# A change to a kernel

A Trainium2 kernel in raw Bass. Each change is traced through the code before it is run; then its result is given, and at the end why.

## The inputs

From the reference program:

~~~python
D_MODEL = 1024
BATCH = 1
SEQ = 512
DEPTH = 2
DEC_BATCH = 8
DEC_SEQ = 8
PAST_LEN = 512
PAGE_SIZE = 128
N_MIXERS = 2
N_FOX_LAYERS = (DEPTH + 1) // 2
N_MLSTM_LAYERS = DEPTH // 2
FOX_HEADS = 16
FOX_HEAD_DIM = D_MODEL // FOX_HEADS
FOX_Q_BLOCK = 128
FOX_IN = 3 * D_MODEL + FOX_HEADS
MLSTM_HEADS = 8
MLSTM_DV = D_MODEL // MLSTM_HEADS
MLSTM_DK = MLSTM_DV // 2
MLSTM_CHUNK = 64
MLSTM_IN = 2 * MLSTM_HEADS * MLSTM_DK + 2 * D_MODEL + 2 * MLSTM_HEADS
MOE_GROUPS = 4
MOE_EXPERTS_PER_GROUP = 8
MOE_EXPERTS = MOE_GROUPS * MOE_EXPERTS_PER_GROUP
MOE_TOP_K = 2
MOE_HIDDEN = 256
RMS_EPS = 1e-6
F32 = jnp.float32
kernel_name = 'hybrid_fox_mlstm_hmoe_step'
~~~

The reference program's inputs, by name, type and shape:

~~~text
x_prompt: float32 [1, 512, 1024]
x_sample: float32 [8, 8, 1024]
cache_k: float32 [1, 40, 128, 16, 64]
cache_v: float32 [1, 40, 128, 16, 64]
cache_logf: float32 [1, 40, 128, 16]
page_table: int32 [8, 4]
state_C: float32 [1, 8, 8, 64, 128]
state_n: float32 [1, 8, 8, 64]
state_m: float32 [1, 8, 8]
norm_mix: float32 [2, 1024]
norm_ffn: float32 [2, 1024]
norm_final: float32 [1024]
fox_w_in: float32 [1, 1024, 3088]
fox_b_f: float32 [1, 16]
fox_w_out: float32 [1, 1024, 1024]
mlstm_w_in: float32 [1, 1024, 3088]
mlstm_b_i: float32 [1, 8]
mlstm_b_f: float32 [1, 8]
mlstm_head_norm: float32 [1, 8, 128]
mlstm_w_out: float32 [1, 1024, 1024]
moe_w_group: float32 [2, 1024, 4]
moe_b_group: float32 [2, 4]
moe_w_router: float32 [2, 1024, 32]
moe_b_router: float32 [2, 32]
moe_w_gate: float32 [2, 32, 1024, 256]
moe_w_up: float32 [2, 32, 1024, 256]
moe_w_down: float32 [2, 32, 256, 1024]
~~~

## The kernel

This version passes the check below. Parts that the changes do not touch are left out, as marked.

~~~python
from contextlib import ExitStack
import numpy as np
import concourse.bass as bass
from concourse import mybir
F32 = mybir.dt.float32
I32 = mybir.dt.int32
U32 = mybir.dt.uint32
ALU = mybir.AluOpType
ACT = mybir.ActivationFunctionType
AX = mybir.AxisListType.X
P = 128
D = 1024
KC = D // P
PROMPT, SB, SS = 512, 8, 8
SAMP = SB * SS
NT = PROMPT // P + 1
TOK = PROMPT + SAMP
ROWS = [P] * (NT - 1) + [SAMP]
FH, FD = 16, 64
PAIRS = FH // 2
# ... lines 21 to 37 left out
CONSTS = [("ident", P), ("fold4", FH), ("neg_causal", P), ("neg_causal_t", P), ("before", P), ("ones", PAST + SS),
# ... lines 39 to 47 left out
FOX = [("qT", PAIRS * TOK), ("kT", PAIRS * TOK), ("v", NT * D), ("kpg", NPAGE * D), ("vpg", NPAGE * D),
       ("dbias", 2 * (PAST + SAMP)), ("qbd", SB * PAIRS * 32), ("kS", PAIRS * SAMP), ("negS", SAMP),
       ("sc", 6 * PROMPT), ("spread", PROMPT), ("tri", 4 * TRI[NT - 1])]
# ... lines 51 to 54 left out
def constants():
    c = {n: np.zeros((P, w), np.float32) for n, w in CONSTS}
    i, r = np.arange(P)[:, None], np.arange(P)[None, :]
    c["ident"][:] = i == r
# ... lines 59 to 81 left out
class Chain:
    def __init__(self, eng, sem, base=0):
        self.eng, self.sem, self.base, self.n = eng, sem, base, 0
    def step(self, ins):
        self.n += 1
        return ins.then_inc(self.sem, 1)
    def wait(self):
        self.eng.wait_ge(self.sem, self.base + self.n)
    def __call__(self, ins):
        self.step(ins)
        self.wait()
def trunk(nc, i, o):
    with ExitStack() as ctx:
        def lasting(name):
            return ctx.enter_context(nc.semaphore(name))
        phases = []
        sets = [[lasting(f"set{n}_{k}") for k in range(SET)] for n in range(2)]
        taken = []
        def sem(name):
            while len(taken) <= len(phases):
                taken.append([])
            taken[len(phases)].append(name)
            return sets[len(phases) % 2][len(taken[len(phases)]) - 1]
        def sb(name, shape, dt=F32, where=ctx):
            return where.enter_context(nc.sbuf_tensor(name, shape, dt))
        ps = ctx.enter_context(nc.psum_tensor("ps", [P, 8, 512], F32))
        psf = ps[:].rearrange("p b n -> p (b n)")
# ... lines 109 to 114 stand in the diff
        cst = sb("cst", [P, CW])
        x = sb("x", [P, NT, D])
        rows = sb("rows", [P, NT, D])
        turned = sb("turned", [P, KC, TOK])
        gains = sb("gains", [P, 4, KC])
        sq = sb("sq", [P, NT])
        ms = sb("ms", [P, NT])
        rstd = sb("rstd", [P, NT])
        half = sb("half", [P, 1])
        small_m = sb("small_m", [MH, 2 + SB])
        bi, bf_m, m0T = small_m[:, 0:1], small_m[:, 1:2], small_m[:, 2:2 + SB]
        share = [sb(f"share{j}", [P, NT]) for j in range(2)]
        def const(name, p=P):
            at, w = OFFSET[name]
            return cst[0:p, at:at + w]
        ident = const("ident")
        passed = lasting("passed")
        def alone(eng):
            eng.sem_inc(passed, 1)
        back_in = [[lasting(f"back_in{layer}_{n}") for n in range(NT)] for layer in range(2)]
        out_in, x_again = [lasting(f"out_in{c}") for c in range(KC)], lasting("x_again")
        W0_AT = 2 * 8 * D - SB * NPAGE
        back = []
        gl_in, last_gain = lasting("gl_in"), []
        BEGUN = ((0, 1), (0, 2))
        def project_tile(pe, layer, w, n, chunks):
            for c in chunks:
                pe.wait_ge(out_in[c], 16 * (layer + 1))
                for half in range(2):
                    pe.matmul(ps[:, 2 * n + half, :], turned[:, c, n * P:(n + 1) * P], w[:, c, half * 512:half * 512 + 512],
                              start=(c == 0), stop=False)
        def idle_products(pe, count, bank):
            for _ in range(count):
                pe.matmul(ps[:, bank, :], ident, const("ones")[:, 0:512], start=True, stop=True)
# ... lines 149 to 165 left out
        def fox():
# ... lines 167 to 172 left out
            qT = part("qT").rearrange("p (c t) -> p c t", c=PAIRS)
            kT = part("kT").rearrange("p (c t) -> p c t", c=PAIRS)
# ... lines 175 to 188 left out
        def fox_project(pages, arena, qT, kT, v, tri):
# ... lines 190 to 218 left out
            halves = turned[:].rearrange("p c (u t) -> p c u t", u=2)
# ... lines 220 to 276 left out
            def load_gain(eng, layer, k, landed):
                g = i["norm_ffn" if k else "norm_mix"]
                eng.dma_start(gains[:, 2 * layer + k, :], g[layer, :].rearrange("(p c) -> p c", c=KC)).then_inc(landed, 16)
# ... lines 280 to 355 left out
            def weight_sums(eng, ch, unit, before_third=None):
                B, (T1, T2, T4) = operands(unit)
                pieces = [slice(0, KH)] if before_third is None else [slice(c, c + 1) for c in range(KH)]
                for out, left, right in ((T1, B[0][1], B[0][0]), (T2, B[1][1], T1), (T4, B[1][0], T2), (B[0][1], B[1][1], B[0][1])):
                    if out is T2 or out is T4:
                        ch.wait()
                    if out is B[0][1] and before_third is not None:
                        eng.wait_ge(before_third, 1)
                    for c in pieces:
                        ch.step(eng.tensor_tensor(out[:, c], left[:, c], right[:, c], ALU.subtract))
                ch.wait()
            def keys(pe, g):
# ... lines 368 to 370 left out
                for c in range(KC):
                    for half in range(2):
                        mm = pe.matmul(ps[:, 2 * (g % 3) + half, 0:HT], wblk[:, g // 4, c, (g % 4) * P:(g % 4 + 1) * P],
                                       turned[:, c, half * HT:(half + 1) * HT], start=(c == 0), stop=(c == KC - 1))
                mm.then_inc(k_done, 1)
            def flip(pe, at):
# ... lines 377 to 381 left out
                for c in range(KC):
                    mm = pe.transpose(ps2[:, 1 + at % 3, c * P:c * P + r], rows[0:r, n, c:D:KC], ident[0:r, 0:r])
                mm.then_inc(flipped, 1)
            def gates_half(pe, half):
                for c in range(KC):
                    g = c % GTILES
                    mm = pe.matmul(ps[g * GW:(g + 1) * GW, 6 + half, 0:HT], wf[:, c, :], turned[:, c, half * HT:(half + 1) * HT],
# ... lines 389 to 397 left out
            def first_half(pe, half):
                for c in range(KC):
                    mm = pe.matmul(ps[:, half, 0:HT], wblk[:, 0, c, 0:P], turned[:, c, half * HT:(half + 1) * HT],
# ... lines 401 to 403 left out
            def turn_past(pe, b):
                if b >= 2:
                    pe.wait_ge(past_kept, b - 1)
                for g in range(NPAGE):
                    mm = pe.transpose(ps[0:FH, 6 + b % 2, g * P:(g + 1) * P], lf_pages[:, b * NPAGE + g, :], ident)
                mm.then_inc(past_turned, 1)
            def turn_keys(pe, n):
# ... lines 411 to 413 left out
                for p in range(PAIRS):
                    mm = pe.transpose(ps2[0:r, 2 + n % 2, p * P:(p + 1) * P], kT[:, p, n * P:n * P + r], ident)
# ... lines 416 to 427 left out
            def pe_(pe):
                pe.wait_ge(ident_in, 16)
                for _ in range(9):
                    pe.matmul(ps[:, 0, 0:P], ident, ident, start=True, stop=True)
# ... lines 432 to 446 left out
                for unit in range(K_UNITS):
# ... lines 448 to 459 left out
                    if unit == 0:
                        pe.wait_ge(lf_ready, 1)
                        for n, r in enumerate(ROWS):
                            mm = pe.transpose(ps[0:r, 6, n * FH:(n + 1) * FH], lf[:, n * P:n * P + r], ident[0:FH, 0:FH])
# ... lines 464 to 527 left out
            def scale_of(unit):
                return FD ** -0.5 if unit >= K_UNITS + V_UNITS else 1.0
            def unit_copies(act, unit):
                x_bank, y_bank, _ = banks(unit)
                wide = 512 if unit in (K_UNITS, K_UNITS + 1) else HT
                for k, (dst, bank) in enumerate(zip(kept_parts(unit), (x_bank, y_bank, x_bank))):
# ... lines 534 to 536 left out
                    act.activation(dst, ps[:, bank, 0:wide], ACT.Copy, scale=scale_of(unit)).then_inc(copied, 1)
                act.wait_ge(product, 7 * unit + 7)
                for dst, cols in places(unit, 1, 0):
                    ins = act.activation(dst, ps[:, x_bank, cols], ACT.Copy, scale=scale_of(unit))
# ... lines 541 to 550 left out
            def keep_sample_values(act):
                act.wait_ge(sv_done, 1)
                for blk in range(2):
                    act.activation(v[0:SAMP, L, blk * 512:blk * 512 + 512], ps[blk * SAMP:(blk + 1) * SAMP, 2 + blk, :], ACT.Copy
                                   ).then_inc(v_kept, 1)
            def act_(act):
# ... lines 557 to 566 left out
                for g in range(2):
                    act.wait_ge(k_done, g + 1)
                    act.activation(kT[:, g, 0:PROMPT].rearrange("d (h t) -> d h t", h=2), ps[:, 2 * g:2 * g + 2, 0:HP], ACT.Copy)
                    act.activation(kT[:, g, PROMPT:TOK].rearrange("d (h t) -> d h t", h=2), ps[:, 2 * g:2 * g + 2, HP:HT], ACT.Copy
# ... lines 571 to 661 left out
                keep_keys(0)
                keep_keys(1)
                unit_sum(dve, K_UNITS, 0)
                keep_keys(2)
                unit_sum(dve, K_UNITS, 1)
                keep_keys(3)
                unit_sum(dve, K_UNITS, 2)
                keep_keys(4)
                for unit in range(K_UNITS + 1, K_UNITS + V_UNITS + Q_UNITS):
                    for k in range(3):
                        unit_sum(dve, unit, k)
            phases.append(dict(sp=sp_, pool=pool_, pe=pe_, act=act_, dve=dve_))
        def load_page(sp, cache, dst, pages, b, g, landed):
            page = sp.value_load(pages[0:1, NPAGE * b + g:NPAGE * b + g + 1], min_val=0, max_val=cache.shape[1] - 1)
            sp.dma_start(dst[:, g, :], cache[0, bass.ds(page, 1)].rearrange("a p h d -> p (a h d)")).then_inc(landed, 16)
        def fox_attention(part, qT, kT, v, pages, w0):
            QT_ = NT - 1
            STEPS = PAIRS * QT_
            W = PAST + SAMP
            tri = part("tri").rearrange("p (u h k) -> p u h k", u=2, h=2)
            spread = part("spread")
            sc = part("sc").rearrange("p (u k) -> p u k", u=6)
            flat = rows[:].rearrange("p n d -> p (n d)")
            pT = flat[:, 0:2 * QT_ * PROMPT].rearrange("p (h k q) -> p h k q", h=2, k=QT_)
            pa = ExitStack()
            negm = sb("pa_negmax", [P, 2 * STEPS], where=pa)
            rsum = sb("pa_sum", [P, 2 * STEPS], where=pa)
            rinv = sb("pa_inv", [P, 2 * STEPS], where=pa)
            dnegtop = sb("dnegtop", [P, SB], where=pa)
            dtotal = sb("dtotal", [P, SB], where=pa)
            drinv = sb("drinv", [P, SB], where=pa)
            kpg = [part("kpg").rearrange("p (g n) -> p g n", g=NPAGE), x[:, 0:NPAGE, :],
                   part("qT", NPAGE * D).rearrange("p (g n) -> p g n", g=NPAGE)]
            vpg = [t.rearrange("p (g n) -> p g n", g=NPAGE)
                   for t in (part("vpg"), part("kT", NPAGE * D), part("sc", NPAGE * D))]
            RING = len(kpg)
            dbias = part("dbias").rearrange("p (u k) -> p u k", u=2)
            qbd = part("qbd").rearrange("p (b h c) -> p b h c", b=SB, h=PAIRS)
            kS = part("kS").rearrange("p (h t) -> p h t", h=PAIRS)
            negS = part("negS")
            KT_ = flat[:, 0:PAIRS * PAST].rearrange("p (c t) -> p c t", c=PAIRS)
            later = part("tri")[:, 6 * PROMPT:]
            pr = later[:, 0:2 * W].rearrange("p (u k) -> p u k", u=2)
            prT = later[:, 2 * W:2 * W + (NPAGE + 1) * P].rearrange("p (g q) -> p g q", q=P)
            d_o = later[:, 2 * W + (NPAGE + 1) * P:2 * W + (NPAGE + 1) * P + 4 * FD]
# ... lines 707 to 714 stand in the diff
            kt_done, kt_kept = sem("dkt_done"), [sem("dkt_kept_a"), sem("dkt_kept_v")]
            ds_done, dtopped, dp_ready = sem("ds_done"), sem("d_topped"), sem("dp_ready")
            db_ready = sem("db_ready")
            dt_done, dt_kept, dts_kept, zero_d = sem("dt_done"), sem("dt_kept"), sem("dts_kept"), sem("d_zero")
            do_done, dinverted, do_kept, dot_done, dot_kept = (sem("do_done"), sem("d_inverted"), sem("do_kept"),
                                                               sem("dot_done"), sem("dot_kept"))
            PREP = 6
            def sp_(sp):
                def pair_rows(p):
                    for t in range(QT_):
                        if p >= 2:
                            sp.wait_ge(m_done, 2 * (QT_ * (p - 2) + t + 1))
                        tri_rows(sp, tri, p, t, tri_in[p % 2][t])
                def past_rows(b):
                    if b >= 2:
# ... lines 730 to 735 stand in the diff
                    pair_rows(p)
                    if p - 2 < NPAGE:
                        load_page(sp, i["cache_k"], kpg[0], pages, 0, p - 2, k_in[0])
                    else:
# ... lines 740 to 751 stand in the diff
                        keys_in(b + 1)
                    past_rows(b)
                def w_chunk(c):
                    sp.dma_start(w0[:, c, :], i["fox_w_out"][0][c * P:(c + 1) * P, :]).then_inc(out_in[c], 16)
                sp.wait_ge(kt_done, PAIRS * (SB - 1))
                w_chunk(0)
                w_chunk(1)
                sp.wait_ge(do_done, SB - 1)
                for c in range(2, 6):
                    w_chunk(c)
                sp.wait_ge(dtopped, SB)
                w_chunk(6)
                w_chunk(7)
                sp.wait_ge(kt_done, PAIRS * SB)
                for n in range(NT - 1):
                    sp.dma_start(x[:, n, :], i["x_prompt"][0, n * P:(n + 1) * P, :]).then_inc(x_again, 16)
                sp.dma_start(x[0:SAMP, NT - 1, :], i["x_sample"].rearrange("b s d -> (b s) d")).then_inc(x_again, 16)
            def pool_(pool):
                def masks(p):
                    for t in range(QT_):
                        pool.wait_ge(tri_in[p % 2][t], 16 * ((p + 1) // 2))
                        mask_rows(pool, tri, p, t, masked)
                masks(1)
                for p in range(2, PAIRS):
                    masks(p)
                    if p - 2 < NPAGE:
                        load_page(pool, i["cache_v"], vpg[0], pages, 0, p - 2, v_in[0])
                pool.wait_ge(masked, QT_ * (PAIRS - 1))
                ch = Chain(pool, dec_own)
                ch(pool.memset(qbd, 0.0))
                for h in range(2):
                    r = slice(h * FD, (h + 1) * FD)
                    for j in range(2):
                        at = 16 * j + 8 * h
                        ch(pool.tensor_copy(qbd[r, :, j:PAIRS:2, at:at + SS].rearrange("d b g s -> d g b s"),
                                            qT[r, j:PAIRS:2, PROMPT:TOK].rearrange("d g (b s) -> d g b s", s=SS)))
# ... lines 788 to 793 left out
                for b in range(SB):
# ... lines 795 to 797 left out
                                       const("dec_mask")[:, b * SAMP:(b + 1) * SAMP].rearrange("p (c s) -> p c s", s=SS),
                                       negS[:, b * SS:(b + 1) * SS].unsqueeze(1).broadcast_to([P, SB, SS]), ALU.add
                                       ).then_inc(db_ready, 1)
                    if b == 1:
                        pool.wait_ge(s_done, STEPS)
                        values_in(1)
                        pool.wait_ge(o_kept, PAIRS)
                        values_in(2)
                    if b >= 2 and b + 1 < SB:
                        pool.wait_ge(do_done, b - 1)
                        values_in(b + 1)
            def scores(pe, s):
                p, t = divmod(s, QT_)
                if s >= 2:
                    pe.wait_ge(m_done, 2 * (s - 1))
                for h in range(2):
                    r = slice(h * FD, (h + 1) * FD)
                    mm = pe.matmul(ps[:, 2 * (s % 2) + h, 0:(t + 1) * P], qT[r, p, t * P:(t + 1) * P], kT[r, p, 0:(t + 1) * P],
                                   start=True, stop=True)
                mm.then_inc(s_done, 1)
            def turn_weights(pe, s):
                t = s % QT_
                for h in range(2):
                    pe.wait_ge(p_ready, 2 * s + h + 1)
                    if s:
                        pe.wait_ge(t_kept[h], s)
                    for k in range(t + 1):
                        mm = pe.transpose(ps[:, 4 + h, k * P:(k + 1) * P], sc[:, (2 * s + h) % 6, k * P:(k + 1) * P], ident)
                    mm.then_inc(t_done, 1)
            def values(pe, p, k):
                if k == 0:
                    for h in range(2):
                        pe.wait_ge(t_kept[h], QT_ * (p + 1))
                    if p:
                        pe.wait_ge(o_kept, p)
                for h in range(2):
# ... lines 834 to 847 stand in the diff
                    if n >= 4:
                        pe.wait_ge(kt_kept[p % 2], (n - 4) // 2 + 1)
                    for g in range(NPAGE):
                        mm = pe.transpose(ps[:, p % 4, g * P:(g + 1) * P], kpg[b % RING][:, g, p * P:(p + 1) * P], ident)
                    mm.then_inc(kt_done, 1)
            def d_turn_weights(pe, b):
                pe.wait_ge(dp_ready, b + 1)
                if b:
                    pe.wait_ge(dot_kept, 2 * b)
                else:
                    pe.wait_ge(o_kept, PAIRS)
                for g in range(NPAGE):
                    pe.transpose(ps[:, 6, g * P:(g + 1) * P], pr[:, b % 2, g * P:(g + 1) * P], ident)
                pe.transpose(ps[0:SAMP, 7, 0:P], pr[:, b % 2, PAST:W], ident).then_inc(dt_done, 1)
            def d_values(pe, b):
                pe.wait_ge(dt_kept, b + 1)
                pe.wait_ge(dts_kept, b + 1)
                pe.wait_ge(v_in[b % RING], 64 * (b // RING + 1))
                if b:
                    pe.wait_ge(do_kept, b)
                for k in range(NPAGE + 1):
                    for g in range(4):
                        src = vpg[b % RING][:, k, :] if k < NPAGE else v[:, NT - 1, :]
                        mm = pe.matmul(ps[32 * g:32 * g + 32, 7, P:P + 4 * FD], prT[:, k, 32 * g:32 * g + 32],
                                       src[:, 4 * FD * g:4 * FD * (g + 1)], start=(k == 0), stop=(k == NPAGE))
                mm.then_inc(do_done, 1)
            def d_scores(pe, b):
                for u in range(2):
                    pe.wait_ge(kt_kept[u], 4 * b + 4)
                if b:
                    pe.wait_ge(dtopped, b)
                else:
                    pe.wait_ge(dec_own, PREP)
                    for h in range(2):
                        pe.wait_ge(t_kept[h], STEPS)
                for bank, keys in ((4, KT_), (5, kS)):
                    for j in range(2):
                        for g in range(4):
                            p = 2 * g + j
                            mm = pe.matmul(ps[32 * g:32 * g + 32, bank, 0:keys.shape[2]], qbd[:, b, p, :], keys[:, p, :],
                                           start=(j == 0), stop=(j == 1))
                mm.then_inc(ds_done, 1)
            def begin(pe, c):
                for n in BEGUN[0]:
                    project_tile(pe, 0, w0, n, [c])
            def d_turn_out(pe, b):
                pe.wait_ge(do_kept, b + 1)
                for t in range(2):
                    mm = pe.transpose(ps[:, 6, t * P:(1 + t) * P], d_o[:, t * P:(t + 1) * P], ident)
                mm.then_inc(dot_done, 1)
            def pe_(pe):
                scores(pe, 0)
                for s in range(STEPS + 2):
                    if s + 1 < STEPS:
                        scores(pe, s + 1)
                    if s == STEPS + 1:
                        pe.wait_ge(m_done, 2 * STEPS)
                        pe.wait_ge(k_in[0], 64)
                        d_turn_keys(pe, 0, range(0, 4))
# ... lines 907 to 920 stand in the diff
                        turn_weights(pe, s - 1)
                for b in range(SB + 1):
                    if 0 < b < SB:
                        pe.wait_ge(k_in[b % RING], 64 * (b // RING + 1))
                        d_turn_keys(pe, b, range(0, 4))
                    if b:
                        d_turn_weights(pe, b - 1)
                    if b == SB:
                        begin(pe, 1)
                    if b < SB:
                        d_turn_keys(pe, b, range(4, PAIRS))
                    if b:
                        d_values(pe, b - 1)
                    if b < SB:
                        d_scores(pe, b)
                    if b == SB - 1:
                        begin(pe, 0)
                    elif b == SB:
                        begin(pe, 2)
                    if b:
                        d_turn_out(pe, b - 1)
                begin(pe, 3)
            def keep_turned(eng, s, h):
                p, t = divmod(s, QT_)
                eng.wait_ge(t_done, 2 * s + h + 1)
                if p:
                    eng.wait_ge(pv_done, QT_ * (p - 1) + t + 1)
                dst = pT[:, h, 0:t + 1, t * P:(t + 1) * P]
                src = ps[:, 4 + h, 0:(t + 1) * P].rearrange("p (k q) -> p k q", q=P)
                if h:
                    eng.tensor_copy(dst, src).then_inc(t_kept[1], 1)
                else:
                    eng.activation(dst, src, ACT.Copy).then_inc(t_kept[0], 1)
            def act_(act):
                def soft(s):
                    t = s % QT_
                    for h in range(2):
                        n = 2 * s + h
# ... lines 959 to 977 stand in the diff
                        if b:
                            act.wait_ge(ds_done, b)
                        else:
                            act.wait_ge(pv_done, QT_ * PAIRS)
                    act.activation(KT_[:, p, :], ps[:, p % 4, :], ACT.Copy).then_inc(kt_kept[0], 1)
                def d_soft(b):
                    act.wait_ge(dtopped, b + 1)
                    act.activation(pr[:, b % 2, :], pr[:, b % 2, :], ACT.Exp, bias=dnegtop[:, b:b + 1], scale=-1.0,
                                   accum_out=dtotal[:, b:b + 1]).then_inc(dp_ready, 1)
                def d_keep_weights(b):
                    act.wait_ge(dt_done, b + 1)
                    if b:
                        act.wait_ge(do_done, b)
                    act.activation(prT[:, 0:NPAGE, :], ps[:, 6, :].rearrange("p (g q) -> p g q", q=P), ACT.Copy
                                   ).then_inc(dt_kept, 1)
                for b in range(SB + 1):
                    if b < SB:
                        d_keep_keys(b, 0)
                    if b:
                        d_soft(b - 1)
                    if b < SB:
                        d_keep_keys(b, 2)
                        d_keep_keys(b, 4)
                    if b:
                        d_keep_weights(b - 1)
                    if b < SB:
                        d_keep_keys(b, 6)
            def dve_(dve):
                def maximum(s):
                    p, t = divmod(s, QT_)
                    w = (t + 1) * P
                    if p:
                        dve.wait_ge(masked, QT_ * (p - 1) + t + 1)
                    dve.wait_ge(s_done, s + 1)
                    for h in range(2):
                        n = 2 * s + h
                        if n >= 6:
                            dve.wait_ge(t_done, n - 5)
                        dve.tensor_tensor_reduce(sc[:, n % 6, 0:w], ps[:, 2 * (s % 2) + h, 0:w], tri[:, (p + 1) % 2, h, TRI[t]:TRI[t] + w],
                                                 -1.0, -NEG, ALU.add, ALU.min, negm[:, n:n + 1]).then_inc(m_done, 1)
                def invert(p):
                    n = 2 * QT_ * p
# ... lines 1020 to 1026 stand in the diff
                    if s >= 9 and s % QT_ == 1:
                        output((s - 9) // QT_)
                    if 2 <= s < STEPS + 2:
                        keep_turned(dve, s - 2, 1)
                    if s >= 5 and s % QT_ == 1:
                        invert((s - 5) // QT_)
                    if s < STEPS:
                        maximum(s)
                output(PAIRS - 1)
                dve.memset(prT[SAMP:P, NPAGE, :], 0.0).then_inc(zero_d, 1)
                dve.wait_ge(zero_d, 1)
                def d_keep_keys(b, p):
                    dve.wait_ge(kt_done, PAIRS * b + p + 1)
                    if b and p == 1:
                        dve.wait_ge(ds_done, b)
                    elif p == 1:
                        dve.wait_ge(pv_done, QT_ * PAIRS)
                    dve.tensor_copy(KT_[:, p, :], ps[:, p % 4, :]).then_inc(kt_kept[1], 1)
                def d_maximum(b):
                    dve.wait_ge(ds_done, b + 1)
                    dve.wait_ge(db_ready, b + 1)
                    dve.wait_ge(db_in[b % 2], 16 * (b // 2 + 1))
                    if b >= 2:
                        dve.wait_ge(dt_done, b - 1)
                    dve.tensor_tensor_reduce(pr[:, b % 2, :], psf[:, 4 * 512:4 * 512 + W], dbias[:, b % 2, :], -1.0, -NEG,
                                             ALU.add, ALU.min, dnegtop[:, b:b + 1]).then_inc(dtopped, 1)
                def d_invert(b):
                    dve.wait_ge(dp_ready, b + 1)
                    dve.reciprocal(drinv[:, b:b + 1], dtotal[:, b:b + 1]).then_inc(dinverted, 1)
                def d_keep_new_weights(b):
                    dve.wait_ge(dt_done, b + 1)
                    if b:
                        dve.wait_ge(do_done, b)
                    dve.tensor_copy(prT[0:SAMP, NPAGE, :], ps[0:SAMP, 7, 0:P]).then_inc(dts_kept, 1)
                def d_keep_out(b):
                    dve.wait_ge(do_done, b + 1)
                    dve.wait_ge(dinverted, b + 1)
                    if b:
                        dve.wait_ge(dot_done, b)
                    dve.tensor_scalar(d_o, ps[:, 7, P:P + 4 * FD], drinv[:, b:b + 1], None, ALU.mult).then_inc(do_kept, 1)
                def d_place(b):
                    dve.wait_ge(dot_done, b + 1)
                    for h in range(2):
                        r = slice(h * FD, (h + 1) * FD)
                        src = ps[r, 6, SS * h:SS * h + SS]
                        src = bass.AP(src.tensor, src.offset, [src.ap[0], [32, 4], [P + 16, 2], [1, SS]])
                        dve.tensor_copy(turned[r, :, PROMPT + b * SS:PROMPT + (b + 1) * SS].rearrange("d (g t) q -> d g t q", t=2),
# ... lines 1074 to 1094 left out
            pa.close()
        def out_and_experts(layer, w):
# ... lines 1097 to 1105 left out
            spare = turned[:].rearrange("p c t -> p (c t)")
# ... lines 1107 to 1156 left out
            def used(eng):
                eng.wait_ge(index_ready, 3)
                return eng.value_load(ctl[0:1, MORE:MORE + 1], min_val=0, max_val=MORE)
# ... lines 1160 to 1270 left out
            def multiply_out(pe):
                for c in range(KC):
                    pe.wait_ge(out_in[c], 16 * (layer + 1))
                    for n in range(L):
                        if n in BEGUN[layer] and c < KC // 2:
                            continue
                        for half in range(2):
                            mm = pe.matmul(ps[:, 2 * n + half, :], turned[:, c, n * P:(n + 1) * P],
# ... lines 1279 to 1282 left out
                for c in range(KC):
                    for half in range(2):
                        mm = pe.matmul(ps[half * SAMP:(half + 1) * SAMP, half, :], turned[:, c, PROMPT:TOK],
                                       w[:, c, half * 512:half * 512 + 512], start=(c == 0), stop=(c == KC - 1))
                mm.then_inc(multiplied, 1)
            def flip(pe, n):
# ... lines 1289 to 1296 left out
                for c in range(KC):
                    mm = pe.transpose(ps2[:, (1, 2, 1, 2, 0)[n], c * P:c * P + r], rows[0:r, n, c:D:KC], ident[0:r, 0:r])
                mm.then_inc(flipped, 1)
            def logits(pe, n):
                r = ROWS[n]
                pe.wait_ge(gained, n + 1)
                for c in range(KC):
                    half = c % 2
                    mm = pe.matmul(psf[half * SLOT:(half + 1) * SLOT, 6 * 512 + n * P:6 * 512 + n * P + r], wr[:, c, :],
                                   turned[:, c, n * P:n * P + r], start=(c < 2), stop=(c >= KC - 2))
# ... lines 1307 to 1332 left out
            def turn_rows(pe, p, s):
                for c in range(KC):
                    mm = pe.transpose(psf[:, c * P:(c + 1) * P], xg[:, s, c:D:KC], ident)
# ... lines 1336 to 1347 left out
            def turn_hidden(pe, p):
                for m in range(2):
                    mm = pe.transpose(ps[:, 4, m * P:(m + 1) * P], hid[:, m:HID:2], ident)
# ... lines 1351 to 1427 left out
            def scale(act, n):
                r = ROWS[n]
                act.wait_ge(rooted, n + 1)
                act.activation(rows[0:r, n, :], x[0:r, n, :], ACT.Copy, scale=rstd[0:r, n:n + 1]).then_inc(scaled, 1)
# ... lines 1432 to 1434 left out
            def keep_hidden(act, p):
                act.wait_ge(at_done, p + 1)
                act.activation(aT[p % 2], ps[:, 4, 0:2 * P].rearrange("p (m t) -> p m t", t=P), ACT.Copy).then_inc(at_kept, 1)
            def keep_rows_act(act, p, s):
                act.wait_ge(y_done, p + 1)
                act.activation(y[:, s, 0:512], ps[:, 5, :], ACT.Copy).then_inc(y_kept_a, 1)
# ... lines 1441 to 1475 left out
            def keep_gained(dve, n):
                r = ROWS[n]
                dve.wait_ge(flipped, n + 1)
                dve.tensor_tensor(turned[:, :, n * P:n * P + r],
# ... lines 1480 to 1640 left out
        def mlstm_project(qT, kT, knat, vaug, og, nat, carryb, C, qs, ws, tri01, negg_dram, small, zone):
# ... lines 1642 to 1668 left out
            v_done, v_kept, o_done, o_kept = sem("mv_done"), sem("mv_kept"), sem("mo_done"), sem("mo_kept")
# ... lines 1670 to 1736 left out
            def narrow(pe, g, k, bank, done):
                for c in range(KC):
                    for half in range(2):
                        mm = pe.matmul(ps[:, bank + half, 0:HT], wblk[k % 3][:, c, g * P:(g + 1) * P],
                                       turned[:, c, half * HT:(half + 1) * HT], start=(c == 0), stop=(c == KC - 1))
                mm.then_inc(done, 1)
            def turn_keys(pe, n):
# ... lines 1744 to 1746 left out
                for p in range(MPAIRS):
                    mm = pe.transpose(ps[0:r, 6 + n % 2, p * P:(p + 1) * P], kT[:, p, n * P:n * P + r], ident)
                mm.then_inc(kn_done, 1)
            def turn_gates(pe):
                pe.wait_ge(exped, 1)
                pe.wait_ge(kn_kept, NT)
                for n, r in enumerate(ROWS):
                    for k, src in enumerate((a, enm, wk)):
                        pe.transpose(ps[0:r, 6, (n * 4 + k) * MH:(n * 4 + k + 1) * MH], src[:, n * P:n * P + r], ident[0:MH, 0:MH])
                pe.transpose(ps[0:SAMP, 6, ((NT - 1) * 4 + 3) * MH:NT * 4 * MH], wint, ident[0:MH, 0:MH])
# ... lines 1757 to 1762 left out
                pe.transpose(ps[:, 7, 32:32 + SB * MPAIRS], nT, ident[0:SB * MPAIRS, 0:SB * MPAIRS]).then_inc(nat_done, 1)
# ... lines 1764 to 1771 left out
            def wide(pe, first, done, kept):
                for m in range(2 * L):
# ... lines 1774 to 1779 left out
                    for c in range(KC):
                        mm = pe.matmul(ps[:, m % 4, :], turned[:, c, n * P:(n + 1) * P], wblk[k % 3][:, c, :],
# ... lines 1782 to 1789 left out
                for c in range(KC):
                    for blk in range(2):
                        mm = pe.matmul(ps[blk * SAMP:(blk + 1) * SAMP, 4 + blk, :], turned[:, c, PROMPT:TOK],
                                       wblk[(first + blk) % 3][:, c, :], start=(c == 0), stop=(c == KC - 1))
                mm.then_inc(done, 1)
            def gates_half(pe, half):
                for c in range(KC):
                    g = c % GTILES
                    mm = pe.matmul(ps[g * GW:(g + 1) * GW, 6 + half, 0:HT], wg[:, c, :], turned[:, c, half * HT:(half + 1) * HT],
# ... lines 1799 to 1808 left out
            def first_half(pe, half, chunks):
                for c in chunks:
                    mm = pe.matmul(ps[:, 4 + half, 0:HT], wblk[0][:, c, 0:P], turned[:, c, half * HT:(half + 1) * HT],
# ... lines 1812 to 1814 left out
            def flip(pe, n):
# ... lines 1816 to 1819 left out
                for c in range(KC):
                    mm = pe.transpose(ps2[:, n % 2, c * P:c * P + r], rows[0:r, n, c:D:KC], ident[0:r, 0:r])
                mm.then_inc(flipped, 1)
            def pe_(pe):
# ... lines 1824 to 1853 left out
                wide(pe, 4, o_done, o_kept)
            def act_(act):
# ... lines 1856 to 1864 left out
                for g in range(4):
                    act.wait_ge(k_done, g + 1)
                    bank = 2 * ((g + 2) % 3)
                    act.activation(kT[:, g, :].rearrange("d (h t) -> d h t", h=2), ps[:, bank:bank + 2, 0:HT], ACT.Copy
# ... lines 1869 to 1871 left out
                for g in range(4):
                    act.wait_ge(q_done, g + 1)
                    bank = 2 * ((g + 6) % 3)
                    act.activation(qT[:, g, :].rearrange("d (h t) -> d h t", h=2), ps[:, bank:bank + 2, 0:HT], ACT.Copy,
                                   scale=MK ** -0.5).then_inc(q_kept, 1)
                for n, r in enumerate(ROWS):
                    act.wait_ge(kn_done, n + 1)
                    act.activation(knat[0:r, n, :], ps[0:r, 6 + n % 2, :], ACT.Copy).then_inc(kn_kept, 1)
                for m in range(2 * L):
                    blk, n = divmod(m, L)
                    act.wait_ge(o_done, m + 1)
                    act.activation(og[:, n, blk * 512:blk * 512 + 512], ps[:, m % 4, :], ACT.Sigmoid).then_inc(o_kept, 1)
# ... lines 1884 to 1887 left out
                for blk in range(2):
                    act.activation(og[0:SAMP, L, blk * 512:blk * 512 + 512], ps[blk * SAMP:(blk + 1) * SAMP, 4 + blk, :], ACT.Sigmoid
                                   ).then_inc(o_kept, 1)
            def scale(act, n):
                r = ROWS[n]
                act.wait_ge(rooted, n + 1)
                act.activation(rows[0:r, n, :], x[0:r, n, :], ACT.Copy, scale=rstd[0:r, n:n + 1]).then_inc(scaled, 1)
            def dve_(dve):
# ... lines 1896 to 1900 left out
                def keep(n):
                    r = ROWS[n]
                    dve.wait_ge(flipped, n + 1)
                    dve.tensor_tensor(turned[:, :, n * P:n * P + r], ps2[:, n % 2, :].rearrange("p (c t) -> p c t", t=P)[:, :, 0:r],
# ... lines 1905 to 1983 left out
                for k in range(2 * L):
                    blk, n = divmod(k, L)
                    dve.wait_ge(o_kept, k + 1)
# ... lines 1987 to 1994 left out
                for blk in range(2):
                    dve.wait_ge(o_kept, 2 * L + blk + 1)
# ... lines 1997 to 2000 left out
        def mlstm():
# ... lines 2002 to 2017 left out
            negg_dram = nc.dram_tensor("negg_rows", (MH, TOK), F32, kind="Internal").ap()
# ... lines 2019 to 2031 left out
        def mlstm_cells(qT, kT, knat, vaug, og, nat, carryb, C, qs, ws, tri01, negg_dram, zone, w1):
# ... lines 2033 to 2207 left out
            def flip(pe, p):
# ... lines 2209 to 2214 left out
                for h in range(2):
                    for t in range(KT):
                        mm = pe.transpose(ps[:, 2 + h, t * P:(t + 1) * P], rows_[:, t, h, :], ident)
                mm.then_inc(f_done, 1)
            def flip_samples(pe):
                pe.wait_ge(sst_ready, 1)
                pe.wait_ge(w_ready, PER_PAIR + 4)
                for h in range(MH):
                    mm = pe.transpose(ps[:, 2, h * SAMP:(h + 1) * SAMP], staged[R, 1, h * MV:(h + 1) * MV], ident[R, R])
# ... lines 2224 to 2244 left out
            def pe_(pe):
# ... lines 2246 to 2264 left out
                pe.transpose(ps[0:NN, 7, 0:P], nn[:], ident).then_inc(nn_turned, 1)
# ... lines 2266 to 2300 left out
            def keep_flipped(act, p):
                act.wait_ge(f_done, p + 1)
                act.activation(turned[:, 2 * p:2 * p + 2, 0:PROMPT], ps[:, 2:4, :], ACT.Copy).then_inc(f_kept, 1)
            def act_(act):
                exps(act, 0, range(KT))
                act.wait_ge(cp_done, 1)
                for u in range(2):
                    ins = act.activation(cp[:, 2 * u:2 * u + 2, :], ps[:, 6 + u, :].rearrange("p (c v) -> p c v", v=256)[:, :, 0:A], ACT.Copy)
# ... lines 2309 to 2315 left out
                act.activation(n_rows[:], ps[0:NN, 7, 0:P], ACT.Copy).then_inc(nn_kept, 1)
                for p in range(1, MPAIRS + 1):
# ... lines 2318 to 2323 left out
                    if p == 1:
                        act.wait_ge(sf_done, 1)
                        act.activation(turned[:, :, PROMPT:TOK], ps[:, 2, :].rearrange("p (h t) -> p h t", t=SAMP), ACT.Copy
# ... lines 2327 to 2459 left out
        def run(eng, who):
            for n, phase in enumerate(phases):
                if who == phase.get("clears", "pool") and n:
                    for s in sets[(n - 1) % 2][0:len(taken[n - 1])]:
                        eng.sem_clear(s)
                if who in phase:
                    phase[who](eng)
                eng.drain().then_inc(together, 1)
                if who == "sp" and "late" in phase:
                    phase["late"](eng)
                eng.wait_ge(together, 5 * (n + 1))
                alone(eng)
# ... lines 2472 to 2486 left out
OUTS = [("y_prompt", (1, PROMPT, D)), ("y_sample", (SB, SS, D)),
        ("k_prompt", (1, 1, PROMPT, FH, FD)), ("v_prompt", (1, 1, PROMPT, FH, FD)), ("logf_prompt", (1, 1, PROMPT, FH)),
        ("k_sample", (1, SB, SS, FH, FD)), ("v_sample", (1, SB, SS, FH, FD)), ("logf_sample", (1, SB, SS, FH)),
        ("C_prompt", (1, 1, MH, MK, MV)), ("n_prompt", (1, 1, MH, MK)), ("m_prompt", (1, 1, MH)),
        ("C_sample", (1, SB, MH, MK, MV)), ("n_sample", (1, SB, MH, MK)), ("m_sample", (1, SB, MH))]
def kernel(**inputs):
# ... lines 2493 to 2496 left out
    for name, a in dict(inputs, consts=constants()).items():
        a = np.ascontiguousarray(a)
        arrays["in_" + name] = a
        ins[name] = nc.dram_tensor("in_" + name, a.shape, mybir.dt.from_np(a.dtype), kind="ExternalInput").ap()
    for name, shape in OUTS:
        outs[name] = nc.dram_tensor("out_" + name, shape, F32, kind="ExternalOutput").ap()
# ... lines 2503 to 2505 left out
~~~

## The check

Each version is built for the chip and then run in the instruction-level simulator with its race detector on. The run must end, and the outputs must be finite and agree with the reference within bounds. A version can fail by a data race, a semaphore race, a deadlock, NaN or inf, wrong values, a read of memory that it has not written, or a refusal by the build. The simulator fills memory that was never written with NaN and refuses most reads of bytes that still belong to an earlier tile.

## Change 1, to the kernel above

~~~diff
--- before.py
+++ after.py
@@ -109,6 +109,7 @@
         ps2 = ps[:].rearrange("p (c b) n -> p c (b n)", b=2)
         h_dram = [nc.dram_tensor(f"h_rows{n}", (TOK, D), F32, kind="Internal").ap() for n in range(2)]
         y_dram = nc.dram_tensor("expert_rows", (2 * TOK, D), F32, kind="Internal").ap()
+        rinv_dram = nc.dram_tensor("rinv_rows", (PAIRS, 2, NT - 1, P), F32, kind="Internal").ap()
         negc_dram = nc.dram_tensor("negc_rows", (FH, PROMPT), F32, kind="Internal").ap()
         negs_dram = nc.dram_tensor("negs_rows", (FH, SB, PAST), F32, kind="Internal").ap()
         negs_new_dram = nc.dram_tensor("negs_new_rows", (FH, SB * SS), F32, kind="Internal").ap()
@@ -707,8 +708,8 @@
             tri_in = [[sem(f"tri_in{u}_{t}") for t in range(QT_)] for u in range(2)]
             masked, s_done, m_done = sem("pa_masked"), sem("pa_s_done"), sem("pa_m_done")
             p_ready, t_done, t_kept = sem("pa_p_ready"), sem("pa_t_done"), [sem("pa_t_kept_a"), sem("pa_t_kept_v")]
-            inverted, pv_done, rb_done, rb_kept, o_kept = (sem("pa_inverted"), sem("pa_pv_done"), sem("pa_rb_done"),
-                                                            sem("pa_rb_kept"), sem("pa_o_kept"))
+            inverted, pv_done, rb_out, rb_in, o_kept = (sem("pa_inverted"), sem("pa_pv_done"), sem("pa_rb_out"),
+                                                         sem("pa_rb_in"), sem("pa_o_kept"))
             dec_in, dec_own = sem("dec_in"), sem("dec_own")
             k_in, v_in = [sem(f"dk_in{u}") for u in range(RING)], [lasting(f"dv_in{u}") for u in range(RING)]
             db_in = [sem("db_in0"), sem("db_in1")]
@@ -730,6 +731,16 @@
                         sp.wait_ge(dtopped, b - 1)
                     sp.dma_start(dbias[:, b % 2, 0:PAST], negs_dram[:, b, :].unsqueeze(1).broadcast_to([FH, SS, PAST])
                                  ).then_inc(db_in[b % 2], 16)
+                def spread_rows(p):
+                    sp.wait_ge(inverted, p + 1)
+                    sp.dma_start(rinv_dram[p].rearrange("h t q -> q t h"), rinv[:, 2 * QT_ * p:2 * QT_ * (p + 1)].rearrange("q (t h) -> q t h", h=2)
+                                 ).then_inc(rb_out, 16)
+                    sp.wait_ge(rb_out, 16 * (p + 1))
+                    if p:
+                        sp.wait_ge(o_kept, p)
+                    for h in range(2):
+                        sp.dma_start(spread[h * FD:(h + 1) * FD, :], rinv_dram[p, h:h + 1].rearrange("a t q -> a (t q)").broadcast_to([FD, PROMPT])
+                                     ).then_inc(rb_in, 16)
                 pair_rows(1)
                 sp.dma_start(negS, negs_new_dram.unsqueeze(1).broadcast_to([FH, SS, SB * SS])).then_inc(dec_in, 16)
                 for p in range(2, PAIRS):
@@ -740,12 +751,15 @@
                         past_rows(p - 2 - NPAGE)
                     if p >= PAIRS - NPAGE:
                         load_page(sp, i["cache_k"], kpg[1], pages, 1, p - PAIRS + NPAGE, k_in[1])
+                    spread_rows(p - 2)
+                spread_rows(PAIRS - 2)
                 def keys_in(b):
                     for g in range(NPAGE):
                         load_page(sp, i["cache_k"], kpg[b % RING], pages, b, g, k_in[b % RING])
                 sp.wait_ge(s_done, STEPS)
                 sp.wait_ge(dec_own, PREP)
                 keys_in(2)
+                spread_rows(PAIRS - 1)
                 for b in range(2, SB):
                     if b + 1 < SB:
                         sp.wait_ge(kt_done, PAIRS * (b - 1))
@@ -834,14 +848,6 @@
                     mm = pe.matmul(ps[h * FD:(h + 1) * FD, 6, k * P:PROMPT], v[:, k, (2 * p + h) * FD:(2 * p + h + 1) * FD],
                                    pT[:, h, k, k * P:PROMPT], start=(k == 0), stop=(k == QT_ - 1))
                 mm.then_inc(pv_done, 1)
-            def spread_sums(pe, p):
-                pe.wait_ge(inverted, p + 1)
-                for t in range(QT_):
-                    for h in range(2):
-                        n = 2 * (QT_ * p + t) + h
-                        mm = pe.matmul(ps[h * FD:(h + 1) * FD, 7, t * P:(t + 1) * P], rinv[:, n:n + 1].broadcast_to([P, FD]),
-                                       ident, start=True, stop=True)
-                mm.then_inc(rb_done, 1)
             def d_turn_keys(pe, b, pairs):
                 for p in pairs:
                     n = PAIRS * b + p
@@ -907,14 +913,11 @@
                     if s == STEPS + 1:
                         for k in range(QT_):
                             values(pe, PAIRS - 1, k)
-                        spread_sums(pe, PAIRS - 1)
                     elif s >= 5:
                         p, k = divmod(s - 5, QT_)
                         if k == 0:
                             turn_weights(pe, s - 1)
                         values(pe, p, k)
-                        if k == 2:
-                            spread_sums(pe, p)
                         if k:
                             turn_weights(pe, s - 1)
                     elif s:
@@ -959,19 +962,11 @@
                         act.wait_ge(m_done, n + 1)
                         act.activation(sc[:, n % 6, 0:(t + 1) * P], sc[:, n % 6, 0:(t + 1) * P], ACT.Exp, bias=negm[:, n:n + 1],
                                        scale=-1.0, accum_out=rsum[:, n:n + 1]).then_inc(p_ready, 1)
-                def keep_spread(p):
-                    act.wait_ge(rb_done, p + 1)
-                    if p:
-                        act.wait_ge(o_kept, p)
-                    act.activation(spread, ps[:, 7, :], ACT.Copy).then_inc(rb_kept, 1)
                 for s in range(STEPS + 3):
                     if 2 <= s < STEPS + 2:
                         keep_turned(act, s - 2, 0)
-                    if s >= 8 and s % QT_ == 0:
-                        keep_spread((s - 8) // QT_)
                     if s < STEPS:
                         soft(s)
-                keep_spread(PAIRS - 1)
                 def d_keep_keys(b, p):
                     act.wait_ge(kt_done, PAIRS * b + p + 1)
                     if p == 0:
@@ -1020,7 +1015,7 @@
                     dve.wait_ge(p_ready, n + 2 * QT_)
                     dve.reciprocal(rinv[:, n:n + 2 * QT_], rsum[:, n:n + 2 * QT_]).then_inc(inverted, 1)
                 def output(p):
-                    dve.wait_ge(rb_kept, p + 1)
+                    dve.wait_ge(rb_in, 32 * (p + 1))
                     dve.wait_ge(pv_done, QT_ * (p + 1))
                     dve.tensor_tensor(turned[:, p, 0:PROMPT], ps[:, 6, :], spread, ALU.mult).then_inc(o_kept, 1)
                 for s in range(STEPS + 3):
~~~

### Trace

1. Hunks in order.
   - `rinv_dram`: a new internal DRAM tensor of shape (8, 2, 4, 128).
   - Semaphores: `rb_done, rb_kept` become `rb_out, rb_in`. That is five names before and five after, so the count taken from `sets` is unchanged.
   - SP: new `spread_rows(p)`, which stores `rinv` to DRAM and then issues two broadcast loads into `spread`.
   - SP calls: `spread_rows(p - 2)` inside the loop, `spread_rows(PAIRS - 2)` after it, and `spread_rows(PAIRS - 1)` after `keys_in(2)`.
   - PE: `spread_sums` and both its calls are removed (it wrote bank 7).
   - ACT: `keep_spread` is removed (it copied bank 7 to `spread`).
   - DVE: `output` waits `rb_in` at 32(p+1).

2. Are the values the same? The old matmul against `ident` put rinv[q, n], with n = 2(4p+t)+h, at partitions h·64.., column t·128+q. The store views columns 8p..8p+7 as `(t h)`, so column 2t+h goes to `rinv_dram[p][h, t, q]`. Both sides have shape [128, 4, 2]. The load `rinv_dram[p, h:h+1]` is (1, 4, 128), becomes (1, 512) and is broadcast to [64, 512]. Column t·128+q receives the same rinv value. For p=7, columns 56..63 of 64 are in range. The mapping is identical.

3. Are the DMA operands legal? `spread[h * FD:(h + 1) * FD, :]` starts at partition 0 or 64 and is contiguous. The source repeats, and the Trainium skill's DMA page allows a repeating source. The store has an outermost size of 128 and a last dim h that steps 512 elements in DRAM. The same page says a strided last dim lowers to one descriptor per element. That is 1024 four-byte pieces, 64 per engine plus the completion one, far below 65,535. It is slow but legal by that page; whether the builder objects to such a last dim is not shown by the printed lines.

4. Does anything read `rinv` or the DRAM rows too early? `sp.wait_ge(inverted, p + 1)` follows the DVE reciprocal of pair p, which increments `inverted` on completion. The store adds 16 to `rb_out`, and `sp.wait_ge(rb_out, 16 * (p + 1))` precedes the loads. Only one store is ever in flight, so 16, 32, …, 128 each mean full landing. The DRAM read-after-write is ordered by a completion count, not by queue order. Each p has its own DRAM row, so no write-after-read arises.

5. Can `rb_in` be met by the wrong increments? Two loads for pair p bring it from 32p to 32(p+1). The loads for p+1 are issued only after `sp.wait_ge(o_kept, p + 1)`, and `output(p)` increments `o_kept` after its own wait for 32(p+1). At p=0 the total possible is 32; at p=3, 128; at p=7, 256. The DVE wait always equals the full sum of everything issued, so partial engine counts cannot satisfy it.

6. Is `spread` overwritten while read? The previous reader is `output(p-1)`. Its completion makes `o_kept` equal p, and `if p: sp.wait_ge(o_kept, p)` stands before both loads. The last user is `output(7)`. `vpg[2]` is 4096 columns starting at `sc` (3072), so it covers `spread` (512) and 512 columns of `tri`. Its writer, `values_in(2)`, follows `pool.wait_ge(o_kept, PAIRS)`, so it lands after the final read.

7. Can SP block the ring of `tri` rows for ever? Take spread q, issued after `pair_rows(q+2)`. That needs `m_done` up to 8q+8, the maxima of pair q only. `inverted` q+1 comes from DVE at s = 4q+5, after `maximum(4q+4)`, which uses pair q+1, already loaded by `pair_rows(q+1)`.
   - First: q=0 needs s=5; pair 1 was loaded before the loop, and `o_kept` is not waited on.
   - Middle: q=3 waits `o_kept` 3, from `output(2)` at s=17, which needs `rb_in` 96 from spread 2, earlier on SP, and `pv_done` 12 from PE at its s=16.
   - DVE meets `output(3)` at s=21, after `invert(3)` at s=17, so it waits only on work already enabled. `maximum(20)`, pair 5 t=0, uses rows loaded before spread 3.

   No cycle is found here.

8. The tail: q=5 is issued at loop p=7, then q=6 directly. `inverted` 7 and `o_kept` 6 both come at DVE s=29. Next, `keys_in(2)` waits `s_done` 32 and `dec_own` 6. Does reaching either need spread 7? `scores(31)` is issued at PE s=30 and waits `m_done` 60, the maxima through s=29. `values(6, 0)` at PE s=29 needs `o_kept` 6, from DVE s=29. `output(6)` at s=33 uses `rb_in` 224, supplied by spread 6, before `keys_in(2)`. So `s_done` 32 arrives without spread 7.

9. `dec_own`: Pool waits `masked` 28, which needs every `tri` row of pairs 1..7, all issued before `spread_rows(5)`. Then come the memset and four copies; the sixth step lies in lines 788 to 793, left out. The visible Pool wait on `o_kept` 8 stands later, under `b == 1`, after PREP is complete. `keys_in(2)` itself only issues loads.

10. Spread 7 then waits `inverted` 8, from `invert(7)` at DVE s=33, which needs `p_ready` 64 from ACT. It also waits `o_kept` 7, from `output(6)`. PE at s=33 waits `m_done` 64 and `k_in[0]` 64, then runs keys 0..3 into banks 0..3, and `values(7, 0)` needs `o_kept` 7. `output(7)` after the DVE loop gets `rb_in` 256. SP then goes on to `keys_in(3)` under `kt_done` 8, from PE b=0, which needs `kt_kept` from DVE after `output(7)`. Everything in that line is supplied earlier.

11. Did removed waits guard anything else? On ACT, `keep_spread` gated bank 7 and `spread` only. `soft` is still gated by `m_done`, `keep_turned` by `pv_done`, and the write of `KT_` over `pT` by `pv_done` 32. On PE, `spread_sums` waited `inverted`; the next users of banks 6 and 7, in `d_turn_weights(0)`, wait `o_kept` 8. No bank 7 reader remains before `d_keep_new_weights`, which follows `dt_done`. The `prT` memset follows `output(7)` on DVE, as before.

12. The phase end: `rb_out` is waited on by SP to 128 and `rb_in` by DVE to 256, so no DMA increment trails into the phase whose clear reuses the set. `rinv` lives in `pa`, and its last store has landed by then.

13. Weighing: no ordering, count or address fault was found. The riskiest new access is the broadcast load into `spread`, closed by `sp.wait_ge(o_kept, p)` and `dve.wait_ge(rb_in, 32 * (p + 1))`. What doubt remains is a build objection to the element-wise store and the unseen sixth Pool step. The forecast is a pass.

Verdict before the run: it passes the check (chance of passing: 82 in 100).

### Result

The version was refused by the build.

~~~text
ValueError: Your last dimension for rinv_rows ap.ap=[[1, 128], [128, 4], [512, 2]] isn't contiguous! This results in O(n) DMAs for 1 element each. Fix or silence with `dma_start(..., allow_slow_non_contiguous=True)` or `with nc.allow_non_contiguous_dma(reason=...)`, which add [1, 1] padding
  line 2469, in _: run(sp, "sp")
  line 2461, in run: phase[who](eng)
  line 754, in sp_: spread_rows(p - 2)
  line 736, in spread_rows: sp.dma_start(rinv_dram[p].rearrange("h t q -> q t h"), rinv[:, 2 * QT_ * p:2 * QT_ * (p + 1)].rearrange("q (t h) -> q t h", h=2)
~~~

## Trying a fix

The message names the DRAM side of the store in `spread_rows`: `[[1, 128], [128, 4], [512, 2]]` is q, t, h after `rearrange("h t q -> q t h")`. Its last dimension h steps 512 elements, so every descriptor moves one element, and the build refuses that. Step 3 of the trace saw this form but took it as legal. The change set it off with `rinv_dram` of shape (PAIRS, 2, NT - 1, P) and this store. Ordering the store as (t q) only moves the stride about, because q lies on partitions. A repair must give store and loads contiguous last dimensions. Keeping t innermost does so: `reciprocal` writes (h t) columns, DRAM holds (h, q, t), `spread` receives (q t), and `output` reads it through a strided view, which an engine may do.

~~~diff
--- before.py
+++ after.py
@@ -110,5 +110,5 @@
         h_dram = [nc.dram_tensor(f"h_rows{n}", (TOK, D), F32, kind="Internal").ap() for n in range(2)]
         y_dram = nc.dram_tensor("expert_rows", (2 * TOK, D), F32, kind="Internal").ap()
-        rinv_dram = nc.dram_tensor("rinv_rows", (PAIRS, 2, NT - 1, P), F32, kind="Internal").ap()
+        rinv_dram = nc.dram_tensor("rinv_rows", (PAIRS, 2, P, NT - 1), F32, kind="Internal").ap()
         negc_dram = nc.dram_tensor("negc_rows", (FH, PROMPT), F32, kind="Internal").ap()
         negs_dram = nc.dram_tensor("negs_rows", (FH, SB, PAST), F32, kind="Internal").ap()
@@ -734,5 +734,5 @@
                 def spread_rows(p):
                     sp.wait_ge(inverted, p + 1)
-                    sp.dma_start(rinv_dram[p].rearrange("h t q -> q t h"), rinv[:, 2 * QT_ * p:2 * QT_ * (p + 1)].rearrange("q (t h) -> q t h", h=2)
+                    sp.dma_start(rinv_dram[p].rearrange("h q t -> q h t"), rinv[:, 2 * QT_ * p:2 * QT_ * (p + 1)].rearrange("q (h t) -> q h t", h=2)
                                  ).then_inc(rb_out, 16)
                     sp.wait_ge(rb_out, 16 * (p + 1))
@@ -740,5 +740,5 @@
                         sp.wait_ge(o_kept, p)
                     for h in range(2):
-                        sp.dma_start(spread[h * FD:(h + 1) * FD, :], rinv_dram[p, h:h + 1].rearrange("a t q -> a (t q)").broadcast_to([FD, PROMPT])
+                        sp.dma_start(spread[h * FD:(h + 1) * FD, :], rinv_dram[p, h:h + 1].rearrange("a q t -> a (q t)").broadcast_to([FD, PROMPT])
                                      ).then_inc(rb_in, 16)
                 pair_rows(1)
@@ -1014,9 +1014,12 @@
                     n = 2 * QT_ * p
                     dve.wait_ge(p_ready, n + 2 * QT_)
-                    dve.reciprocal(rinv[:, n:n + 2 * QT_], rsum[:, n:n + 2 * QT_]).then_inc(inverted, 1)
+                    dve.reciprocal(rinv[:, n:n + 2 * QT_].rearrange("q (h t) -> q h t", h=2),
+                                   rsum[:, n:n + 2 * QT_].rearrange("q (t h) -> q h t", h=2)).then_inc(inverted, 1)
                 def output(p):
                     dve.wait_ge(rb_in, 32 * (p + 1))
                     dve.wait_ge(pv_done, QT_ * (p + 1))
-                    dve.tensor_tensor(turned[:, p, 0:PROMPT], ps[:, 6, :], spread, ALU.mult).then_inc(o_kept, 1)
+                    dve.tensor_tensor(turned[:, p, 0:PROMPT].rearrange("d (t q) -> d t q", q=P),
+                                      ps[:, 6, :].rearrange("d (t q) -> d t q", q=P),
+                                      spread.rearrange("d (q t) -> d t q", t=QT_), ALU.mult).then_inc(o_kept, 1)
                 for s in range(STEPS + 3):
                     if s >= 9 and s % QT_ == 1:
~~~

The store's DRAM pattern becomes [[4, 128], [512, 2], [1, 4]], with runs of four elements on both sides, and each load reads 512 contiguous elements. Column 4q + t of `spread` meets product column 128t + q, so values stay the same. No semaphore, count or space changes. The risk lies in an operand shape the build dislikes, or an ordering fault the refusal hid; steps 4 to 10 hold on recounting, so a pass is likely. Chance of passing: 85 in 100.

The patched version passed the check.

The run confirms that the build accepts the new patterns and that the whole change passes the check; the patched version was not run on a chip. The patch cures the fault for the check, with no added wait and no flag. It gives up the unit-step read of `spread`: `output` now steps 4 elements. The first text says that a repair "must" give contiguous last dimensions; the message also offers `allow_slow_non_contiguous=True` and `nc.allow_non_contiguous_dma`, which add [1, 1] padding.

## Why change 1 failed

The deciding rule is the builder's: in raw Bass, as here, `dma_start` refuses a DRAM operand whose last dimension is not contiguous when no opt-in is given. It comes from the message; the Trainium skill's DMA page adds that such a dimension should be rearranged to be contiguous. Before the change no DMA touched `rinv`: the matmul against `ident` moved q from partitions to columns, so no DMA operand had to do it.

On a chip. The build refuses this version, so no program exists and nothing reaches a chip.

The trace in hindsight. Step 3 reached the right line and worked out the right pattern, then weighed it against 65,535 descriptors per engine. That limit concerns the hardware's queue count and says nothing of the builder's contiguity check. The same skill row tells authors to rearrange such a last dim, which was the warning to weigh.

The printed code shows the deciding fact: the rearrange puts h last, and the `dma_start` carries no opt-in. Step 13 repeated the doubt but called the broadcast load into `spread` the riskiest new access, which was the wrong choice: the refused access is the store before it.

The ordering counts in steps 4, 5, 7, 8 and 10 agree with the code. The failing build ended before they could be tested. The patched version keeps every wait and increment of the change, and it passed.

To carry over. When a change adds a `dma_start` whose DRAM operand is rearranged or sliced, write out its [step, count] list. If the last step is above 1 with a count above 1 and no opt-in is given, expect this builder to refuse it, even where, as here, the descriptors per engine are far below 65,535.
